# A change to a kernel

A Trainium2 kernel in Tile. Each change is traced through the code before it is run; then its result is given, and at the end why.

## The inputs

From the reference program:

~~~python
D_MODEL = 2048
BATCH = 1
SEQ = 256
DEPTH = 2
F32 = jnp.float32
NORM_EPS = 1e-6
HALF = D_MODEL // 2
DN_DK = 128
DN_DV = 128
DN_HEADS = HALF // DN_DV
DN_QK = DN_HEADS * DN_DK
DN_V = DN_HEADS * DN_DV
DN_CONV = 4
DN_CHUNK = 64
LRU_WIDTH = HALF
LRU_BLOCKS = 8
LRU_BLK = LRU_WIDTH // LRU_BLOCKS
LRU_CONV = 4
LRU_C = 8.0
SWA_DIM = 128
SWA_HEADS = HALF // SWA_DIM
SWA_W = SWA_HEADS * SWA_DIM
SWA_BRANCHES = ((128, 1), (512, 4), (2048, 16))
SWA_BLOCK = 128
RET_DK = 128
RET_DV = 256
RET_HEADS = HALF // RET_DV
RET_QK = RET_HEADS * RET_DK
RET_V = RET_HEADS * RET_DV
RET_CHUNK = 64
GN_EPS = 1e-5
D_FF = 4 * D_MODEL
PLE_DIM = 256
N_EVEN = (DEPTH + 1) // 2
N_ODD = DEPTH // 2
EV_SPLITS = (2 * DN_QK + DN_V, DN_V, DN_HEADS, DN_HEADS, LRU_WIDTH, LRU_WIDTH)
EV_IN = sum(EV_SPLITS)
EV_OUT = DN_V + LRU_WIDTH
OD_SPLITS = (SWA_W, SWA_W, SWA_W, RET_QK, RET_QK, RET_V, RET_V)
OD_IN = sum(OD_SPLITS)
OD_OUT = SWA_W + RET_V
~~~

The reference program's inputs, by name, type and shape:

~~~text
x: float32 [1, 256, 2048]
p: float32 [2, 1, 256, 256]
ln_mix_w: float32 [2, 2048]
ln_mlp_w: float32 [2, 2048]
ln_ple_w: float32 [2, 2048]
w_up: float32 [2, 2048, 8192]
w_down: float32 [2, 8192, 2048]
w_ple_proj: float32 [2, 256, 2048]
w_ple_gate: float32 [2, 2048, 2048]
ln_final_w: float32 [2048]
ev_w_in: float32 [1, 2048, 6160]
ev_w_out: float32 [1, 2048, 2048]
dn_conv_w: float32 [1, 4, 3072]
dn_a_log: float32 [1, 8]
dn_dt_bias: float32 [1, 8]
dn_norm_w: float32 [1, 128]
lru_conv_w: float32 [1, 4, 1024]
lru_conv_b: float32 [1, 1024]
lru_wa: float32 [1, 8, 128, 128]
lru_ba: float32 [1, 1024]
lru_wx: float32 [1, 8, 128, 128]
lru_bx: float32 [1, 1024]
lru_lambda: float32 [1, 1024]
od_w_in: float32 [1, 2048, 6144]
od_w_out: float32 [1, 2048, 2048]
~~~

## The kernel

This version passes the check below. Parts that the changes do not touch are left out, as marked.

~~~python
import math
from contextlib import ExitStack
import numpy as np
import concourse.bass as bass
import concourse.tile as tile
from concourse import mybir
from concourse._compat import with_exitstack
F32 = mybir.dt.float32
F32R = mybir.dt.float32r
AF = mybir.ActivationFunctionType
ALU = mybir.AluOpType
AX = mybir.AxisListType
PSUM = bass.MemoryType.PSUM
D = 2048
T = 256
NT = 2
P = 128
KT = D // P
HEADS = 8
DFF = 4 * D
PLE = 256
NB = 512
NORM_EPS = 1e-6
GN_EPS = 1e-5
L2_EPS = 1e-6
LRU_C = 8.0
QK_SCALE = 128.0 ** -0.5
RET_HEADS = 4
KC = 2
AHEAD = 1
NEG = -1e30
LEVELS = (2, 4, 8, 16, 32, 64)
S = 32
SB = P // S
C_IDENT, C_CUM, C_NEG, C_ONE, C_D32, C_LVL = 0, 128, 256, 384, 512, 640
C_IC = C_LVL + 128 * len(LEVELS)
C_M1C = C_IC + S
C_ALL = C_M1C + S
# ... lines 39 to 49 left out
    for n, b in enumerate(LEVELS):
        same = (i[:, None] // (2 * b)) == (i[None, :] // (2 * b))
        low = ((i[:, None] // b) % 2 == 1) & ((i[None, :] // b) % 2 == 0)
        base[:, C_LVL + n * P:C_LVL + (n + 1) * P] = same & low
    q = np.arange(T)[:, None]
    k = np.arange(T)[None, :]
    rel = q - k
    count = ((rel >= 0) & (rel <= 128)).astype(np.float64)
    count += (rel >= 0) & (rel % 4 == 0)
    count += (rel >= 0) & (rel % 16 == 0)
    with np.errstate(divide="ignore"):
        lnc = np.log(count)
    swa = np.zeros((P, HEADS, 384), np.float32)
    for h in range(HEADS):
        slope = 2.0 ** (-8.0 * (h + 1) / HEADS)
        full = np.where(count > 0, lnc - slope * rel, NEG)
        swa[:, h, 0:128] = full[0:128, 0:128]
        swa[:, h, 128:384] = full[128:256, :]
    ret = np.zeros((P, RET_HEADS, 384), np.float32)
    for h in range(RET_HEADS):
        lg = math.log1p(-(2.0 ** (-5.0 - h)))
        dt = np.where(rel >= 0, np.exp(np.maximum(rel, 0) * lg), 0.0).T * QK_SCALE
        ret[:, h, 0:256] = dt[0:128, :]
        ret[:, h, 256:384] = dt[128:256, 128:256]
    return base, swa.reshape(P, -1), ret.reshape(P, -1)
class Background:
    def __init__(self):
        self.lanes = {}
    def add(self, lane, gen):
        self.lanes.setdefault(lane, []).append(gen)
    def step(self, lane):
        q = self.lanes.get(lane)
        while q:
            try:
                next(q[0])
                return True
            except StopIteration:
                q.pop(0)
        return False
    def tick(self, rates):
        for lane in list(self.lanes):
            for _ in range(rates.get(lane, 1)):
                if not self.step(lane):
                    break
    def drain(self, lane):
        while self.step(lane):
            pass
def together(*gens):
    gens = list(gens)
    while gens:
        for g in list(gens):
            try:
                next(g)
            except StopIteration:
                gens.remove(g)
                continue
            yield
@with_exitstack
def trunk_kernel(ctx, tc, a, out):
    nc = tc.nc
    x = a["x"][0]
    cpool = ctx.enter_context(tc.tile_pool(name="const", bufs=1))
    hpool = ctx.enter_context(tc.tile_pool(name="resid", bufs=1))
    xpool = ctx.enter_context(tc.tile_pool(name="xT", bufs=7))
    wpool = ctx.enter_context(tc.tile_pool(name="w", bufs=3))
    spool = ctx.enter_context(tc.tile_pool(name="small", bufs=2))
    acc_p = ctx.enter_context(tc.tile_pool(name="acc", bufs=4, space=PSUM))
    mis_p = ctx.enter_context(tc.tile_pool(name="mis", bufs=4, space=PSUM))
    def mtile():
        return mis_p.tile([P, NB], F32, tag="m", name="mps")
    def atile():
        return acc_p.tile([P, NB], F32, tag="acc", name="acc")
    bg = Background()
    rates = {"tail": 1, "dn": 2, "stats": 0}
    h = hpool.tile([P, NT, D], F32, name="h")
    base = cpool.tile([P, C_ALL], F32, name="base")
    nc.sync.dma_start(out=base[:, 0:P], in_=a["c_base"][:, 0:P])
    vec1 = cpool.tile([P, P], F32, name="vec1")
    vec2 = cpool.tile([P, 96], F32, name="vec2")
    vec0 = cpool.tile([P, 32], F32, name="vec0")
    half = cpool.tile([P, 16], F32, name="half")
    mhalf = cpool.tile([P, 16], F32, name="mhalf")
    nc.gpsimd.memset(half, 0.5)
    nc.gpsimd.memset(mhalf, -0.5)
    ident = base[:, C_IDENT:C_IDENT + P]
    cum = base[:, C_CUM:C_CUM + P]
    negm = base[:, C_NEG:C_NEG + P]
    ones = base[:, C_ONE:C_ONE + P]
    d32 = base[:, C_D32:C_D32 + P]
    ic = base[:, C_IC:C_IC + S]
    m1c = base[:, C_M1C:C_M1C + S]
    def transpose(dst, src):
        nc.tensor.transpose(dst, src, ident)
    def power(dst, src, exps):
        nc.gpsimd.tensor_tensor(out=dst, in0=src, in1=exps, op=ALU.pow)
    def bc(v, n=P):
        return v.rearrange("p (m o) -> p m o", o=1).to_broadcast([P, v.shape[1], n])
    def rep(v, n):
        return v.rearrange("p (o w) -> p o w", o=1).to_broadcast([P, n, v.shape[1]])
    def q4(v):
        return v.rearrange("p (a b) -> p a b", a=4)
    def split_w(src, nk, ncol):
        raw = wpool.tile([P, KC, NB], F32, tag="raw", name="wraw", bufs=4)
        hi = wpool.tile([P, KC, NB], F32R, tag="hi", name="whi")
        lo = wpool.tile([P, KC, NB], F32R, tag="lo", name="wlo")
        r, w, l = (v[:, :nk, :ncol] for v in (raw, hi, lo))
        with tc.high_priority(offset=AHEAD):
            nc.sync.dma_start(out=r, in_=src.rearrange("(k p) n -> p k n", p=P))
            nc.scalar.copy(out=w, in_=r)
            nc.vector.tensor_tensor(out=l, in0=r, in1=w, op=ALU.subtract)
        return w, l
    class XT:
        def __init__(self, pool=None):
            self.g = {}
            self.pool = pool or xpool
        def group(self, g):
            if g not in self.g:
                self.g[g] = self.pool.tile([P, 4, 2, T], F32R, tag="xt", name="xt")
            return self.g[g]
        def put(self, k, n, src, scale=None):
            o = k % 4
            g = self.group(k // 4)
            w, l = g[:, o:o + n, 0, :], g[:, o:o + n, 1, :]
            if len(src.shape) == 2:
                w, l = g[:, o, 0, :], g[:, o, 1, :]
            if scale is None:
                nc.scalar.copy(out=w, in_=src)
                nc.vector.tensor_tensor(out=l, in0=src, in1=w, op=ALU.subtract)
            else:
                nc.scalar.activation(out=w, in_=src, func=AF.Copy, scale=scale)
                nc.vector.scalar_tensor_tensor(
                    out=l, in0=src, scalar=scale, in1=w, op0=ALU.mult, op1=ALU.subtract
                )
        def hi(self, k):
            return self.g[k // 4][:, k % 4, 0, :]
        def lo(self, k):
            return self.g[k // 4][:, k % 4, 1, :]
    def chunks(kts, rows, w, col, ncol, before=None):
        n = len(kts)
        for c in range(0, n, KC):
            if before:
                before(c)
            m = min(KC, n - c)
            assert all(rows[c + j] == rows[c] + j for j in range(m))
            yield c, m, split_w(w[rows[c] * P:(rows[c] + m) * P, col:col + ncol], m, ncol)
    def project(ps, xt, kts, w, col, ncol=NB, row_of=None):
        n = len(kts)
        for c, m, (wh, wl) in chunks(kts, row_of or list(kts), w, col, ncol):
            for j in range(m):
                xh, xl = xt.hi(kts[c + j]), xt.lo(kts[c + j])
                first, last = c + j == 0, c + j == n - 1
                for t in range(NT):
                    s = slice(t * P, (t + 1) * P)
                    nc.tensor.matmul(out=ps[t], lhsT=xh[:, s], rhs=wh[:, j, :], start=first, stop=False)
                    nc.tensor.matmul(out=ps[t], lhsT=xh[:, s], rhs=wl[:, j, :], start=False, stop=False)
                    nc.tensor.matmul(out=ps[t], lhsT=xl[:, s], rhs=wh[:, j, :], start=False, stop=last)
                bg.tick(rates)
    def project_T(xt, kts, w, col, row_of=None, before=None):
        n = len(kts)
        banks = [atile() for _ in range(2)]
        ps = [banks[f // 2][:, f % 2 * T:f % 2 * T + T] for f in range(4)]
        for c, m, (wh, wl) in chunks(kts, row_of or list(kts), w, col, NB, before):
            for f in range(4):
# ... lines 213 to 219 left out
                if f % 2:
                    bg.tick(rates)
        return ps
    def acc_pair():
        return [atile() for _ in range(NT)]
    class Norm:
        def __init__(self, which, layer):
            self.which, self.layer = which, layer
            self.xt = XT()
            self.ss = spool.tile([P, NT, 4], F32, tag="ss", name="ss")
            self.cols = None
        def stats(self, b):
            for t in range(NT):
                junk = spool.tile([P, NB], mybir.dt.bfloat16, tag="junk", name="junk", bufs=1)
                nc.scalar.activation(
                    out=junk, in_=h[:, t, b * NB:(b + 1) * NB], func=AF.Square, accum_out=self.ss[:, t, b:b + 1]
                )
        def block(self, b):
# ... lines 238 to 247 left out
            yield
            self.stats(b)
            yield
        def mean_square(self):
            ms = spool.tile([P, NT], F32, tag="ms", name="ms")
            nc.vector.tensor_reduce(out=ms, in_=self.ss, axis=AX.X, op=ALU.add)
            nc.vector.tensor_scalar(out=ms, in0=ms, scalar1=1.0 / D, scalar2=NORM_EPS, op0=ALU.mult, op1=ALU.add)
            return ms
        def rstd(self):
            rs = spool.tile([P, NT], F32, tag="rs", name="rs", bufs=3)
            power(rs, self.mean_square(), mhalf[:, :NT])
            return rs
    class FinalNorm(Norm):
        def __init__(self, lnf):
            self.ss = spool.tile([P, NT, 4], F32, tag="ss", name="ss")
            self.lnf = lnf
        def block(self, b):
            self.stats(b)
            yield
            for t in range(NT):
                o = h[:, t, b * NB:(b + 1) * NB]
                nc.vector.tensor_mul(out=o, in0=o, in1=self.lnf[:, b * NB:(b + 1) * NB])
            yield
    def row_rstd(rs, pool):
        ps = mtile()
        for t in range(NT):
            dg = pool.tile([P, P], F32, tag="dg", name="dg", bufs=1)
            nc.vector.tensor_scalar_mul(out=dg, in0=ident, scalar1=rs[:, t:t + 1])
            nc.tensor.matmul(out=ps[:, t * P:(t + 1) * P], lhsT=ones, rhs=dg, start=True, stop=True)
        rb = pool.tile([P, T], F32, name="rsb", bufs=1)
        nc.scalar.copy(out=rb, in_=ps[:, 0:T])
        return rb
    def softplus(dst, src, pool, n):
        e, d, s, s2, q = (pool.tile([P, n], F32, name=f"sp{v}") for v in range(5))
# ... lines 282 to 288 left out
        for m in (13, 11, 9, 7, 5, 3):
            nc.vector.scalar_tensor_tensor(out=q, in0=q, scalar=1.0 / m, in1=s2, op0=ALU.add, op1=ALU.mult)
        nc.vector.scalar_tensor_tensor(out=q, in0=q, scalar=1.0, in1=s, op0=ALU.add, op1=ALU.mult)
        nc.vector.tensor_scalar(out=d, in0=src, scalar1=0.0, scalar2=None, op0=ALU.max)
        nc.vector.scalar_tensor_tensor(out=dst, in0=q, scalar=2.0, in1=d, op0=ALU.mult, op1=ALU.add)
    def lru_vec(which, k):
        c = 64 + 8 * which + k
        return vec1[:, c:c + 1]
    def dn_tap(j, k):
        return vec2[:, 24 * j + k:24 * j + k + 1]
    def lru_tap(j, k):
        return vec1[:, 96 + 8 * j + k:96 + 8 * j + k + 1]
    def close(norm, b):
        bg.drain("tail")
        bg.add("tail", norm.block(b))
        if b == 3:
            bg.drain("tail")
    def out_proj(yt, w, kts, norm):
        for nb in range(4):
            ps = acc_pair()
            project(ps, yt, kts, w, nb * NB)
            for t in range(NT):
                o = h[:, t, nb * NB:(nb + 1) * NB]
                nc.vector.tensor_add(out=o, in0=o, in1=ps[t])
            close(norm, nb)
    def mlp(layer, norm, after):
        ms = norm.mean_square()
        r2 = spool.tile([P, NT], F32, tag="r2", name="r2")
        nc.vector.reciprocal(out=r2, in_=ms)
        with tc.tile_pool(name="uT", bufs=6) as upool, tc.tile_pool(name="u", bufs=3) as up:
            for fb in range(4):
                ut = XT(upool)
                for nb in range(4):
                    ps = project_T(norm.xt, range(KT), a["w_up"][layer], fb * 2048 + nb * NB)
                    for f in range(4):
                        u = up.tile([P, T], F32, tag="u", name="u")
# ... lines 325 to 327 left out
                for nb in range(4):
                    ps = acc_pair()
                    project(ps, ut, range(KT), a["w_down"][layer], nb * NB, row_of=range(fb * 16, fb * 16 + 16))
                    for t in range(NT):
                        o = h[:, t, nb * NB:(nb + 1) * NB]
                        nc.vector.scalar_tensor_tensor(
                            out=o, in0=ps[t], scalar=r2[:, t:t + 1], in1=o, op0=ALU.mult, op1=ALU.add
                        )
                    if fb == 3:
                        close(after, nb)
    def load_p(layer, pp):
        pT = XT(pp)
        pin = pp.tile([P, NT, PLE], F32, name="pin", bufs=1)
        nc.sync.dma_start(out=pin, in_=a["p"][layer, 0].rearrange("(t p) d -> p t d", p=P))
        pt = mtile()
        for k in range(2):
            for t in range(NT):
                transpose(pt[:, k * T + t * P:k * T + (t + 1) * P], pin[:, t, k * P:(k + 1) * P])
        pT.put(0, 2, pt.rearrange("p (k t) -> p k t", t=T))
        return pT
    def ple(layer, norm, after, pT, pp):
        rs = norm.rstd()
        for nb in range(4):
# ... lines 351 to 353 left out
            for t in range(NT):
                v = pp.tile([P, NB], F32, tag="pe", name="pe", bufs=3)
# ... lines 356 to 359 left out
            for t in range(NT):
                g = pp.tile([P, NB], F32, tag="gate", name="gate", bufs=2)
# ... lines 362 to 366 left out
    def even_mixer(norm, after):
# ... lines 368 to 370 left out
        with ExitStack() as st:
            big = st.enter_context(tc.tile_pool(name="ev", bufs=1))
            tmp = st.enter_context(tc.tile_pool(name="evt", bufs=2))
            dn = st.enter_context(tc.tile_pool(name="dn", bufs=2))
            rows = {}
            def first_rows(c):
                if c % 4 == 0:
                    bg.drain("tail")
                    load_x(c // 4)
                    gen = norm.block(c // 4)
                    for _ in range(4):
                        next(gen)
                    bg.add("stats", gen)
                    if c == 12:
                        load_vectors()
                        rates["stats"] = 1
            def channels(col, consume, after=None):
                if rows:
                    ps = project_T(xt, range(KT), w_in, col)
                else:
                    ps = project_T(xt, range(KT), w_in, col, before=first_rows)
                    bg.drain("stats")
                    rows["rs"] = norm.rstd()
                    rows[0] = row_rstd(rows["rs"], big)
                bg.drain("tail")
                pads = []
                for f in range(4):
                    pad = tmp.tile([P, T + 3], F32, tag="pad", name="pad", bufs=5)
                    nc.vector.tensor_mul(out=pad[:, 3:], in0=ps[f], in1=rows[0])
                    pads.append(pad)
                bg.add("tail", together(*[consume(f, pads[f]) for f in range(2)]))
                bg.add("tail", together(*[consume(f, pads[f]) for f in range(2, 4)]))
                if after:
                    bg.add("tail", after)
            def conv(pad, o, tap, c, bias=None):
                nc.gpsimd.memset(pad[:, 0:3], 0.0)
                if bias is None:
                    nc.vector.tensor_scalar_mul(out=o, in0=pad[:, 0:T], scalar1=tap(0, c))
                else:
                    nc.vector.tensor_scalar(
                        out=o, in0=pad[:, 0:T], scalar1=tap(0, c), scalar2=bias, op0=ALU.mult, op1=ALU.add
                    )
                for j in range(1, 4):
                    nc.vector.scalar_tensor_tensor(
                        out=o, in0=pad[:, j:j + T], scalar=tap(j, c), in1=o, op0=ALU.mult, op1=ALU.add
                    )
            qT = big.tile([P, 8, T], F32, tag="qT", name="qT")
            kT = big.tile([P, 8, T], F32, name="kT")
            ssq = big.tile([P, NT, 16], F32, name="ssq")
            def qk_tile(blk):
                def consume(f, pad):
                    c = blk * 4 + f
                    dst = (qT if blk < 2 else kT)[:, c % 8]
                    cv = tmp.tile([P, T], F32, tag="cv", name="cv")
                    conv(pad, cv, dn_tap, c)
                    yield
                    nc.scalar.activation(out=dst, in_=cv, func=AF.Silu)
                    nc.scalar.activation(out=cv, in_=dst, func=AF.Square)
                    yield
                    pq = mtile()
                    for t in range(NT):
                        nc.tensor.matmul(
                            out=pq[:, t:t + 1], lhsT=cv[:, t * P:(t + 1) * P], rhs=ones[:, 0:1], start=True, stop=True
                        )
                    yield
                    nc.vector.tensor_scalar_add(out=ssq[:, :, c], in0=pq[:, 0:NT], scalar1=L2_EPS)
                    yield
                return consume
            beta = big.tile([P, NT, 8], F32, name="beta")
            g = big.tile([P, NT, 8], F32, name="g")
            gc = big.tile([P, NT, 8], F32, name="gc")
            kd = big.tile([P, 8], F32, name="kd")
            egc = big.tile([P, 8], F32, name="egc")
            dtb = big.tile([P, 8], F32, name="dtb")
            alog = big.tile([P, 8], F32, name="alog")
            ga = big.tile([P, NT, 8], F32, name="ga")
            braw = big.tile([P, KT, 16], F32, name="braw")
            bhi = big.tile([P, KT, 16], F32R, name="bhi")
            blo = big.tile([P, KT, 16], F32R, name="blo")
            def decays():
# ... lines 451 to 465 left out
                bt = tmp.tile([P, T], F32, tag="cv", name="bt")[0:16]
# ... lines 467 to 472 left out
                ba = big.tile([P, NT, 16], F32, name="ba")
# ... lines 474 to 494 left out
            rq = big.tile([P, NT, 8], F32, name="rq")
            sk = big.tile([P, NT, 8], F32, name="sk")
            ck = big.tile([P, NT, 8], F32, name="ck")
            def scales(hh):
                for t in range(NT):
                    s = slice(4 * hh, 4 * hh + 4)
                    power(rq[:, t, s], ssq[:, t, 4 * hh:4 * hh + 4], mhalf[:, 0:4])
                    power(sk[:, t, s], ssq[:, t, 8 + 4 * hh:12 + 4 * hh], half[:, 0:4])
                    nc.vector.reciprocal(out=ck[:, t, s], in_=ssq[:, t, 8 + 4 * hh:12 + 4 * hh])
                    nc.vector.tensor_mul(out=ck[:, t, s], in0=ck[:, t, s], in1=beta[:, t, s])
                    nc.vector.tensor_scalar_mul(out=rq[:, t, s], in0=rq[:, t, s], scalar1=QK_SCALE)
                yield
            vr = big.tile([P, NT, 8, P], F32, name="vr")
            def v_tile(blk):
                def consume(f, pad):
                    hd = blk * 4 + f
                    cv = tmp.tile([P, T], F32, tag="cv", name="cv")
                    conv(pad, cv, dn_tap, 16 + hd)
                    yield
                    nc.scalar.activation(out=cv, in_=cv, func=AF.Silu)
                    yield
                    pt = mtile()
                    for t in range(NT):
                        transpose(pt[:, t * P:(t + 1) * P], cv[:, t * P:(t + 1) * P])
                    yield
                    for t in range(NT):
                        nc.vector.tensor_scalar_mul(
                            out=vr[:, t, hd], in0=pt[:, t * P:(t + 1) * P], scalar1=sk[:, t, hd:hd + 1]
                        )
                    yield
                return consume
            inv, qke = {}, {}
            def solve(t, hh):
                hs = range(4 * hh, 4 * hh + 4)
                sl = slice(t * P, (t + 1) * P)
                def spread(v, mask):
                    return (
                        v.rearrange("p h (o w) -> p h o w", o=1).to_broadcast([P, 4, SB, S]),
                        mask.rearrange("p (o b w) -> p o b w", o=1, b=SB).to_broadcast([P, 4, SB, S]),
                    )
                def wide(v):
                    return v.rearrange("p h (b w) -> p h b w", b=SB)
                def folded(ps):
                    return ps[:, 0:4 * S].rearrange("p (h w) -> p h w", h=4)
                gb = dn.tile([P, 4, P], F32, tag="e", name="gb")
# ... lines 540 to 545 left out
                e = dn.tile([P, 4, P], F32, tag="e", name="e")
                for j, hd in enumerate(hs):
                    nc.vector.scalar_tensor_tensor(
                        out=e[:, j], in0=pg[:, j * P:(j + 1) * P], scalar=gc[:, t, hd:hd + 1], in1=negm,
                        op0=ALU.subtract, op1=ALU.add,
                    )
                nc.scalar.activation(out=e, in_=e, func=AF.Exp)
# ... lines 553 to 557 left out
                mt = dn.tile([P, 4, P], F32, tag="mt", name="mt")
# ... lines 559 to 568 left out
                qk = dn.tile([P, 4, P], F32, tag="qk", name="qk", bufs=4)
# ... lines 570 to 572 left out
                md = dn.tile([P, 4, P], F32, tag="dd", name="md")
# ... lines 574 to 578 left out
                dc = dn.tile([P, 4, S], F32, tag="dc", name="dc")
                dct = dn.tile([P, 4, S], F32, tag="dct", name="dct")
# ... lines 581 to 585 left out
                for n, b in enumerate(LEVELS[:4]):
# ... lines 587 to 591 left out
                    am = dn.tile([P, 4, P], F32, tag="e", name="am")
# ... lines 593 to 602 left out
                dt = dn.tile([P, 4, P], F32, tag="dt", name="dt", bufs=4)
                dd = dn.tile([P, 4, P], F32, tag="dd", name="dd")
# ... lines 605 to 608 left out
                for n, b in enumerate(LEVELS):
# ... lines 610 to 615 left out
                    am = dn.tile([P, 4, P], F32, tag="e", name="am")
# ... lines 617 to 632 left out
            def batched(lhs, rhs):
                ps = mtile()
                for j in range(4):
                    nc.tensor.matmul(out=ps[:, j * P:(j + 1) * P], lhsT=lhs(j), rhs=rhs(j), start=True, stop=True)
                return q4(ps)
            def recur(hh):
                h4 = slice(4 * hh, 4 * hh + 4)
                pt = mtile()
                for j in range(4):
                    transpose(pt[:, j * P:(j + 1) * P], kT[:, 4 * hh + j, 0:P])
                yield
                kdec = dn.tile([P, 4, P], F32, tag="mt", name="kdec")
                nc.vector.tensor_mul(out=kdec, in0=q4(pt), in1=bc(kd[:, h4]))
                yield
                vp = dn.tile([P, 4, P], F32, tag="e", name="vp")
                py = batched(lambda j: inv[0, hh][:, j], lambda j: vr[:, 0, 4 * hh + j])
                yield
                nc.vector.tensor_mul(out=vp, in0=py, in1=bc(ck[:, 0, h4]))
                yield
                pst = batched(lambda j: kdec[:, j], lambda j: vp[:, j])
                yield
                sta = dn.tile([P, 4, P], F32, tag="dd", name="sta")
                nc.scalar.copy(out=sta, in_=pst)
                yield
                po = batched(lambda j: qke[0, hh][:, j], lambda j: vp[:, j])
                yield
                nc.vector.tensor_mul(out=vr[:, 0, h4], in0=po, in1=bc(rq[:, 0, h4]))
                yield
                pks = batched(lambda j: kT[:, 4 * hh + j, P:2 * P], lambda j: sta[:, j])
                yield
                r = dn.tile([P, 4, P], F32, tag="mt", name="r")
                nc.vector.tensor_mul(out=r, in0=pks, in1=bc(egc[:, h4]))
                nc.vector.tensor_sub(out=r, in0=vr[:, 1, h4], in1=r)
                yield
                pqs = batched(lambda j: qT[:, 4 * hh + j, P:2 * P], lambda j: sta[:, j])
                yield
                o1 = vr[:, 1, h4]
                nc.vector.tensor_mul(out=o1, in0=pqs, in1=bc(egc[:, h4]))
                yield
                py = batched(lambda j: inv[1, hh][:, j], lambda j: r[:, j])
                yield
                vp1 = dn.tile([P, 4, P], F32, tag="e", name="vp1")
                nc.vector.tensor_mul(out=vp1, in0=py, in1=bc(ck[:, 1, h4]))
                yield
                po = batched(lambda j: qke[1, hh][:, j], lambda j: vp1[:, j])
                yield
                nc.vector.tensor_add(out=o1, in0=o1, in1=po)
                nc.vector.tensor_mul(out=o1, in0=o1, in1=bc(rq[:, 1, h4]))
                yield
            nw = big.tile([P, 1], F32, name="nw")
            oT = {}
            def out_norm():
                nc.sync.dma_start(out=nw, in_=a["dn_norm_w"].rearrange("o p -> p o"))
                on = big.tile([P, NT, 8], F32, name="on")
                for t in range(NT):
                    for hf in range(2):
                        h4 = slice(4 * hf, 4 * hf + 4)
                        sq = dn.tile([P, 4, P], F32, tag="dd", name="osq")
                        nc.scalar.activation(out=sq, in_=vr[:, t, h4], func=AF.Square)
                        nc.vector.tensor_reduce(out=on[:, t, h4], in_=sq, axis=AX.X, op=ALU.add)
                    yield
                    nc.vector.tensor_scalar(
                        out=on[:, t], in0=on[:, t], scalar1=1.0 / P, scalar2=NORM_EPS, op0=ALU.mult, op1=ALU.add
                    )
                    power(on[:, t], on[:, t], mhalf[:, 0:8])
                    nc.vector.tensor_mul(out=vr[:, t], in0=vr[:, t], in1=bc(on[:, t]))
                    yield
                o = big.tile([P, 8, T], F32, tag="qT", name="oT")
                oT[0] = o
                for k in range(0, 8, 2):
                    pt = mtile()
                    for j in range(2):
                        for t in range(NT):
                            transpose(pt[:, j * T + t * P:j * T + (t + 1) * P], vr[:, t, k + j])
                    yield
                    nc.scalar.activation(
                        out=o[:, k:k + 2], in_=pt.rearrange("p (k t) -> p k t", t=T), func=AF.Copy, scale=nw
                    )
                    yield
            def delta():
                yield from together(solve(0, 0), solve(1, 0))
                yield from together(solve(0, 1), solve(1, 1))
                yield from together(recur(0), recur(1))
                yield from out_norm()
            yt = XT()
            sp8 = big.tile([P, 8], F32, name="sp8")
            nsp8 = big.tile([P, 8], F32, name="nsp8")
            def lru_rates():
                neg = big.tile([P, 8], F32, name="neglam")
                nc.vector.tensor_scalar_mul(out=neg, in0=vec1[:, 88:96], scalar1=-1.0)
                softplus(sp8, neg, big, 8)
                nc.vector.tensor_scalar_mul(out=sp8, in0=sp8, scalar1=LRU_C)
                nc.vector.tensor_scalar_mul(out=nsp8, in0=sp8, scalar1=-1.0)
                yield
            def lru_tile(n):
                return tmp.tile([P, 4, T], F32, tag=n, name=n, bufs=1)
            xc, rr, ii, aa, y4 = {}, {}, {}, {}, {}
            def xr_tile(blk):
                xc[blk] = lru_tile("xc")
                def consume(f, pad):
                    conv(pad, xc[blk][:, f], lru_tap, blk * 4 + f, lru_vec(0, blk * 4 + f))
                    yield
                return consume
            def yr_tile(blk):
                y4[blk] = lru_tile("aa")
                def consume(f, pad):
                    nc.scalar.activation(out=y4[blk][:, f], in_=pad[:, 3:], func=AF.Gelu_apprx_tanh)
                    yield
                return consume
            def lru_gates(blk):
                rr[blk], ii[blk], aa[blk] = lru_tile("rr"), lru_tile("ii"), lru_tile("aa")
                for w, (wname, dst) in enumerate((("lru_wa", rr[blk]), ("lru_wx", ii[blk]))):
                    gw = tmp.tile([P, 4, P], F32, tag="gw", name="gw", bufs=1)
                    nc.sync.dma_start(out=gw, in_=a[wname][0, blk * 4:blk * 4 + 4].rearrange("g i j -> i g j"))
                    for k in range(0, 4, 2):
                        pg = mtile()
                        for j in range(2):
                            nc.tensor.matmul(
                                out=pg[:, j * T:(j + 1) * T], lhsT=gw[:, k + j], rhs=xc[blk][:, k + j],
                                start=True, stop=True,
                            )
                        yield
                        for j in range(2):
                            nc.scalar.activation(
                                out=dst[:, k + j], in_=pg[:, j * T:(j + 1) * T], func=AF.Sigmoid,
                                bias=lru_vec(1 + w, blk * 4 + k + j),
                            )
                        yield
                nc.vector.tensor_mul(out=ii[blk], in0=ii[blk], in1=xc[blk])
                yield
                a2 = lru_tile("xc")
                for k in range(4):
                    c = blk * 4 + k
                    nc.scalar.activation(out=aa[blk][:, k], in_=rr[blk][:, k], func=AF.Exp, scale=nsp8[:, c:c + 1])
                for k in range(4):
                    c = blk * 4 + k
                    nc.scalar.activation(out=rr[blk][:, k], in_=rr[blk][:, k], func=AF.Tanh, scale=sp8[:, c:c + 1])
                nc.scalar.activation(out=a2, in_=aa[blk], func=AF.Square)
                yield
                nc.vector.scalar_tensor_tensor(out=a2, in0=a2, scalar=1.0, in1=rr[blk], op0=ALU.add, op1=ALU.mult)
                nc.scalar.activation(out=a2, in_=a2, func=AF.Sqrt)
                yield
                nc.vector.tensor_mul(out=ii[blk], in0=ii[blk], in1=a2)
                for k in range(4):
                    nc.vector.tensor_tensor_scan(
                        out=rr[blk][:, k], data0=aa[blk][:, k], data1=ii[blk][:, k], initial=0.0,
                        op0=ALU.mult, op1=ALU.add,
                    )
                yield
            def lru_out(blk):
                nc.vector.tensor_mul(out=y4[blk], in0=y4[blk], in1=rr[blk])
                yield
                yt.put(8 + 4 * blk, 4, y4[blk])
                yield
            def z_tile(blk):
                def consume(f, pad):
                    k = blk * 4 + f
                    z = pad[:, 3:]
                    nc.scalar.activation(out=z, in_=z, func=AF.Silu)
                    yield
                    nc.vector.tensor_mul(out=z, in0=z, in1=oT[0][:, k])
                    yt.put(k, 1, z)
                    yield
                return consume
            channels(0, qk_tile(0), decays())
            channels(2 * NB, qk_tile(2), scales(0))
            channels(NB, qk_tile(1))
            bg.add("dn", delta())
            channels(3 * NB, qk_tile(3), scales(1))
            channels(4 * NB, v_tile(0))
            channels(5 * NB, v_tile(1), lru_rates())
            for blk in range(2):
                channels(XR0 + blk * NB, xr_tile(blk), lru_gates(blk))
                channels(YR0 + blk * NB, yr_tile(blk), lru_out(blk))
            bg.drain("dn")
            for blk in range(2):
                channels(Z0 + blk * NB, z_tile(blk))
            bg.drain("tail")
            out_proj(yt, a["ev_w_out"][0], list(range(8, 16)) + list(range(8)), after)
    def odd_mixer(norm, after):
        w_in = a["od_w_in"][0]
        xt = norm.xt
        with ExitStack() as st:
            big = st.enter_context(tc.tile_pool(name="od", bufs=1))
            tmp = st.enter_context(tc.tile_pool(name="odt", bufs=2))
            swab = big.tile([P, HEADS, 384], F32, name="swab")
            nc.sync.dma_start(out=swab, in_=a["c_swa"].rearrange("p (h n) -> p h n", h=HEADS))
            retd = big.tile([P, RET_HEADS, 384], F32, name="retd")
            nc.sync.dma_start(out=retd, in_=a["c_ret"].rearrange("p (h n) -> p h n", h=RET_HEADS))
            rs = norm.rstd()
            rows = {}
            yt = XT()
            def channels(col, dst, then=None):
                ps = project_T(xt, range(KT), w_in, col)
                bg.drain("tail")
                if not rows:
                    rows[0] = row_rstd(rs, big)
                for f in range(4):
                    nc.vector.tensor_mul(out=dst[:, f], in0=ps[f], in1=rows[0])
                if then:
                    bg.add("tail", together(*[then(f) for f in range(4)]))
            def plain(col, dst):
                ps = acc_pair()
                project(ps, xt, range(KT), w_in, col)
                for t in range(NT):
                    nc.scalar.activation(out=dst[:, t], in_=ps[t], func=AF.Copy, scale=rs[:, t:t + 1])
            qT = big.tile([P, 8, T], F32, tag="cqT", name="cqT")
            kT = big.tile([P, 8, T], F32, name="ckT")
            vv = big.tile([P, NT, 1024], F32, name="cv")
            def attend(hd):
                pg = mtile()
                nc.tensor.matmul(out=pg[:, 0:P], lhsT=qT[:, hd, 0:P], rhs=kT[:, hd, 0:P], start=True, stop=True)
                nc.tensor.matmul(out=pg[:, P:384], lhsT=qT[:, hd, P:T], rhs=kT[:, hd, :], start=True, stop=True)
                s = tmp.tile([P, 384], F32, tag="s", name="s")
                nc.vector.scalar_tensor_tensor(
                    out=s, in0=pg[:, 0:384], scalar=QK_SCALE, in1=swab[:, hd], op0=ALU.mult, op1=ALU.add
                )
                yield
                nm = tmp.tile([P, 2], F32, tag="nm", name="nm")
                den = tmp.tile([P, 2], F32, tag="den", name="den")
                for t, sl in enumerate((slice(0, P), slice(P, 384))):
                    nc.vector.tensor_reduce(out=nm[:, t:t + 1], in_=s[:, sl], axis=AX.X, op=ALU.max, negate=True)
                    nc.scalar.activation(
                        out=s[:, sl], in_=s[:, sl], func=AF.Exp, bias=nm[:, t:t + 1], accum_out=den[:, t:t + 1]
                    )
                yield
                nc.vector.reciprocal(out=den, in_=den)
                for t, sl in enumerate((slice(0, P), slice(P, 384))):
                    nc.vector.tensor_scalar_mul(out=s[:, sl], in0=s[:, sl], scalar1=den[:, t:t + 1])
                yield
                pt = mtile()
                for j in range(3):
                    transpose(pt[:, j * P:(j + 1) * P], s[:, j * P:(j + 1) * P])
                sT = tmp.tile([P, 384], F32, tag="sT", name="sT")
                nc.scalar.copy(out=sT, in_=pt[:, 0:384])
                yield
                po = mtile()
                hs = slice(hd * P, (hd + 1) * P)
                nc.tensor.matmul(out=po[:, 0:T], lhsT=vv[:, 0, hs], rhs=sT[:, 0:T], start=True, stop=False)
                nc.tensor.matmul(out=po[:, P:T], lhsT=vv[:, 1, hs], rhs=sT[:, T:384], start=False, stop=True)
                yt.put(hd, 1, po[:, 0:T])
                yield
            rqT = big.tile([P, 4, T], F32, name="rqT")
            rkT = big.tile([P, 4, T], F32, name="rkT")
            rv = big.tile([P, NT, 1024], F32, name="rv")
            ydT = big.tile([P, 8, T], F32, name="ydT")
            def retain(hd):
                pa = mtile()
                nc.tensor.matmul(out=pa[:, 0:T], lhsT=rkT[:, hd, 0:P], rhs=rqT[:, hd, :], start=True, stop=True)
                nc.tensor.matmul(out=pa[:, T:384], lhsT=rkT[:, hd, P:T], rhs=rqT[:, hd, P:T], start=True, stop=True)
                at = tmp.tile([P, 384], F32, tag="s", name="at")
                nc.vector.tensor_mul(out=at, in0=pa[:, 0:384], in1=retd[:, hd])
                yield
                po = mtile()
                hs = slice(hd * T, (hd + 1) * T)
                nc.tensor.matmul(out=po[:, 0:T], lhsT=at[:, 0:P], rhs=rv[:, 0, hs], start=True, stop=True)
                nc.tensor.matmul(out=po[:, T:2 * T], lhsT=at[:, P:T], rhs=rv[:, 0, hs], start=True, stop=False)
                nc.tensor.matmul(out=po[:, T:2 * T], lhsT=at[:, T:384], rhs=rv[:, 1, hs], start=False, stop=True)
                st6 = tmp.tile([P, NT, 6], F32, tag="st6", name="st6")
                mv = tmp.tile([P, NT, 2], F32, tag="mv", name="mv")
                for t in range(NT):
                    nc.vector.bn_stats(out=st6[:, t], in_=po[:, t * T:(t + 1) * T])
                    nc.vector.bn_aggr(out=mv[:, t], in_=st6[:, t])
                yd = tmp.tile([P, NT, T], F32, tag="yd", name="yd")
                rstd = tmp.tile([P, NT], F32, tag="grs", name="grs")
                nc.vector.tensor_scalar_add(out=rstd, in0=mv[:, :, 1], scalar1=GN_EPS)
                power(rstd, rstd, mhalf[:, :NT])
                for t in range(NT):
                    nc.vector.tensor_scalar(
                        out=yd[:, t], in0=po[:, t * T:(t + 1) * T], scalar1=mv[:, t, 0:1], scalar2=rstd[:, t:t + 1],
                        op0=ALU.subtract, op1=ALU.mult,
                    )
                yield
                pt = mtile()
                for j in range(2):
                    for t in range(NT):
                        transpose(pt[:, j * T + t * P:j * T + (t + 1) * P], yd[:, t, j * P:(j + 1) * P])
                nc.scalar.copy(out=ydT[:, 2 * hd:2 * hd + 2], in_=pt.rearrange("p (k t) -> p k t", t=T))
                yield
            def softmax_heads():
                for hd in range(0, HEADS, 2):
                    yield from together(attend(hd), attend(hd + 1))
            def retention_heads():
                for hd in range(0, RET_HEADS, 2):
                    yield from together(retain(hd), retain(hd + 1))
            for b in range(2):
                channels(b * NB, qT[:, 4 * b:4 * b + 4])
            for b in range(2):
                channels(1024 + b * NB, kT[:, 4 * b:4 * b + 4])
            for b in range(2):
                plain(2048 + b * NB, vv[:, :, b * NB:(b + 1) * NB])
            bg.drain("tail")
            bg.add("dn", softmax_heads())
            channels(3072, rqT)
            channels(3584, rkT)
            for b in range(2):
                plain(4096 + b * NB, rv[:, :, b * NB:(b + 1) * NB])
            bg.drain("tail")
            bg.drain("dn")
            bg.add("dn", retention_heads())
            gates = big.tile([P, 8, T], F32, tag="cqT", name="gates")
            for b in range(2):
                gt = gates[:, 4 * b:4 * b + 4]
                def finish(f, b=b, gt=gt):
                    if f == 0:
                        bg.drain("dn")
                    nc.scalar.activation(out=gt[:, f], in_=gt[:, f], func=AF.Silu)
                    nc.vector.tensor_mul(out=gt[:, f], in0=gt[:, f], in1=ydT[:, 4 * b + f])
                    yt.put(8 + 4 * b + f, 1, gt[:, f])
                    yield
                channels(5120 + b * NB, gt, finish)
            bg.drain("tail")
            out_proj(yt, a["od_w_out"][0], range(KT), after)
    vp = ctx.enter_context(tc.tile_pool(name="vecs", bufs=1))
    r0 = vp.tile([32, P], F32, name="r0")
    r1 = vp.tile([P, P], F32, name="r1")
    r2 = vp.tile([P, P], F32, name="r2")
    def rows_of(name):
        return a[name].rearrange("l (k p) -> (l k) p", p=P)
    def load_x(b):
        s = slice(b * NB, (b + 1) * NB)
        nc.sync.dma_start(out=h[:, :, s], in_=x[:, s].rearrange("(t p) d -> p t d", p=P))
        if b == 0:
            nc.sync.dma_start(out=r0, in_=rows_of("ln_mix_w"))
            ps = mtile()
            nc.tensor.transpose(ps[:, 0:32], r0, ident[0:32, 0:32])
            nc.vector.tensor_copy(out=vec0, in_=ps[:, 0:32])
    def load_vectors():
        for n, name in enumerate(("ln_mlp_w", "ln_ple_w")):
            nc.sync.dma_start(out=r1[32 * n:32 * n + 32], in_=rows_of(name))
        for n, name in enumerate(("lru_conv_b", "lru_ba", "lru_bx", "lru_lambda")):
            nc.sync.dma_start(out=r1[64 + 8 * n:72 + 8 * n], in_=rows_of(name))
        nc.sync.dma_start(out=r1[96:P], in_=a["lru_conv_w"][0].rearrange("j (k p) -> (j k) p", p=P))
        nc.sync.dma_start(out=r2[0:96], in_=a["dn_conv_w"][0].rearrange("j (k p) -> (j k) p", p=P))
        nc.sync.dma_start(out=base[:, P:], in_=a["c_base"][:, P:])
        for v, m, src in ((vec1, P, r1), (vec2, 96, r2[0:96])):
            ps = mtile()
            nc.tensor.transpose(ps[:, 0:m], src, ident[0:m, 0:m])
            nc.vector.tensor_copy(out=v, in_=ps[:, 0:m])
    norm = Norm(0, 0)
    lnf = None
    for layer in range(2):
        mix, after = (even_mixer, odd_mixer)[layer], Norm(1, layer)
        mix(norm, after)
        with tc.tile_pool(name="ple", bufs=1) as pp:
            pT = load_p(layer, pp)
            gate = Norm(2, layer)
            mlp(layer, after, gate)
            if layer == 0:
                norm = Norm(0, 1)
            else:
                lnf = pp.tile([P, D], F32, name="lnf")
# ... lines 985 to 996 left out
_INS = [
# ... lines 998 to 1002 left out
def kernel(**inputs):
    import concourse.bacc as bacc
    from concourse.bass_utils import run_bass_kernel_spmd
    nc = bacc.Bacc("TRN2", target_bir_lowering=False, num_devices=1)
    arrays, aps = {}, {}
    named = {n: np.ascontiguousarray(inputs[n]) for n in _INS}
    named.update(zip(("c_base", "c_swa", "c_ret"), shape_constants()))
    for name, v in named.items():
        arrays[f"in_{name}"] = v
        aps[name] = nc.dram_tensor(f"in_{name}", v.shape, mybir.dt.from_np(v.dtype), kind="ExternalInput").ap()
    out = nc.dram_tensor("out_0", (1, T, D), F32, kind="ExternalOutput").ap()
# ... lines 1014 to 1018 left out
~~~

## The check

Each version is built for the chip and then run in the instruction-level simulator with its race detector on. The run must end, and the outputs must be finite and agree with the reference within bounds. A version can fail by a data race, a semaphore race, a deadlock, NaN or inf, wrong values, a read of memory that it has not written, or a refusal by the build. The simulator fills memory that was never written with NaN and refuses most reads of bytes that still belong to an earlier tile. Tile gives a tile its slot at its first write; tiles of one tag take their slots in the order in which the code first writes them, while other ready work may be reordered; a deadlock over slots is found when the kernel is built.

## Change 1, to the kernel above

~~~diff
--- before.py
+++ after.py
@@ -120,7 +120,7 @@
     def atile():
         return acc_p.tile([P, NB], F32, tag="acc", name="acc")
     bg = Background()
-    rates = {"tail": 1, "dn": 2, "stats": 0}
+    rates = {"tail": 1, "dn": 3, "stats": 0}
     h = hpool.tile([P, NT, D], F32, name="h")
     base = cpool.tile([P, C_ALL], F32, name="base")
     nc.sync.dma_start(out=base[:, 0:P], in_=a["c_base"][:, 0:P])
@@ -709,9 +709,17 @@
                         out=o[:, k:k + 2], in_=pt.rearrange("p (k t) -> p k t", t=T), func=AF.Copy, scale=nw
                     )
                     yield
+            done = set()
+            def mark(gen, what):
+                yield from gen
+                done.add(what)
             def delta():
                 yield from together(solve(0, 0), solve(1, 0))
+                while "scales" not in done:
+                    yield
                 yield from together(solve(0, 1), solve(1, 1))
+                while "values" not in done:
+                    yield
                 yield from together(recur(0), recur(1))
                 yield from out_norm()
             yt = XT()
@@ -790,6 +798,7 @@
                     z = pad[:, 3:]
                     nc.scalar.activation(out=z, in_=z, func=AF.Silu)
                     yield
+                    bg.drain("dn")
                     nc.vector.tensor_mul(out=z, in0=z, in1=oT[0][:, k])
                     yt.put(k, 1, z)
                     yield
@@ -798,13 +807,12 @@
             channels(2 * NB, qk_tile(2), scales(0))
             channels(NB, qk_tile(1))
             bg.add("dn", delta())
-            channels(3 * NB, qk_tile(3), scales(1))
+            channels(3 * NB, qk_tile(3), mark(scales(1), "scales"))
             channels(4 * NB, v_tile(0))
-            channels(5 * NB, v_tile(1), lru_rates())
+            channels(5 * NB, v_tile(1), mark(lru_rates(), "values"))
             for blk in range(2):
                 channels(XR0 + blk * NB, xr_tile(blk), lru_gates(blk))
                 channels(YR0 + blk * NB, yr_tile(blk), lru_out(blk))
-            bg.drain("dn")
             for blk in range(2):
                 channels(Z0 + blk * NB, z_tile(blk))
             bg.drain("tail")
@@ -843,6 +851,7 @@
                 pg = mtile()
                 nc.tensor.matmul(out=pg[:, 0:P], lhsT=qT[:, hd, 0:P], rhs=kT[:, hd, 0:P], start=True, stop=True)
                 nc.tensor.matmul(out=pg[:, P:384], lhsT=qT[:, hd, P:T], rhs=kT[:, hd, :], start=True, stop=True)
+                yield
                 s = tmp.tile([P, 384], F32, tag="s", name="s")
                 nc.vector.scalar_tensor_tensor(
                     out=s, in0=pg[:, 0:384], scalar=QK_SCALE, in1=swab[:, hd], op0=ALU.mult, op1=ALU.add
@@ -863,6 +872,7 @@
                 pt = mtile()
                 for j in range(3):
                     transpose(pt[:, j * P:(j + 1) * P], s[:, j * P:(j + 1) * P])
+                yield
                 sT = tmp.tile([P, 384], F32, tag="sT", name="sT")
                 nc.scalar.copy(out=sT, in_=pt[:, 0:384])
                 yield
@@ -870,6 +880,7 @@
                 hs = slice(hd * P, (hd + 1) * P)
                 nc.tensor.matmul(out=po[:, 0:T], lhsT=vv[:, 0, hs], rhs=sT[:, 0:T], start=True, stop=False)
                 nc.tensor.matmul(out=po[:, P:T], lhsT=vv[:, 1, hs], rhs=sT[:, T:384], start=False, stop=True)
+                yield
                 yt.put(hd, 1, po[:, 0:T])
                 yield
             rqT = big.tile([P, 4, T], F32, name="rqT")
@@ -880,6 +891,7 @@
                 pa = mtile()
                 nc.tensor.matmul(out=pa[:, 0:T], lhsT=rkT[:, hd, 0:P], rhs=rqT[:, hd, :], start=True, stop=True)
                 nc.tensor.matmul(out=pa[:, T:384], lhsT=rkT[:, hd, P:T], rhs=rqT[:, hd, P:T], start=True, stop=True)
+                yield
                 at = tmp.tile([P, 384], F32, tag="s", name="at")
                 nc.vector.tensor_mul(out=at, in0=pa[:, 0:384], in1=retd[:, hd])
                 yield
@@ -888,6 +900,7 @@
                 nc.tensor.matmul(out=po[:, 0:T], lhsT=at[:, 0:P], rhs=rv[:, 0, hs], start=True, stop=True)
                 nc.tensor.matmul(out=po[:, T:2 * T], lhsT=at[:, P:T], rhs=rv[:, 0, hs], start=True, stop=False)
                 nc.tensor.matmul(out=po[:, T:2 * T], lhsT=at[:, T:384], rhs=rv[:, 1, hs], start=False, stop=True)
+                yield
                 st6 = tmp.tile([P, NT, 6], F32, tag="st6", name="st6")
                 mv = tmp.tile([P, NT, 2], F32, tag="mv", name="mv")
                 for t in range(NT):
@@ -907,6 +920,7 @@
                 for j in range(2):
                     for t in range(NT):
                         transpose(pt[:, j * T + t * P:j * T + (t + 1) * P], yd[:, t, j * P:(j + 1) * P])
+                yield
                 nc.scalar.copy(out=ydT[:, 2 * hd:2 * hd + 2], in_=pt.rearrange("p (k t) -> p k t", t=T))
                 yield
             def softmax_heads():
~~~

### Trace

1. Hunks in order.
 - `rates`: the `dn` lane steps 3 times per tick instead of 2.
 - `done`, `mark` and two wait loops in `delta`; build-time control flow only.
 - `z_tile`: `bg.drain("dn")` before the read of `oT[0]`.
 - Calls: `scales(1)` and `lru_rates()` wrapped in `mark`; the `bg.drain("dn")` before the Z blocks is removed.
 - `attend`: three new yields, each between PSUM writes to `pg`, `pt`, `po` and their reader.
 - `retain`: three new yields, likewise on `pa`, `po`, `pt`. Tags touched include `m` (4 banks), `s`, `sT`, `st6`, `mv`.
 No new tile, shape or operand appears. No block with semaphores is removed, since Tile makes them.

2. Can a wait loop in `delta` spin for ever during a drain? `drain("dn")` repeats `step` until the lane is empty, so a flag never set would be an endless loop in Python. "scales" is set when `mark(scales(1), ...)` is exhausted. It sits in the tail after both `together` groups of `qk_tile(3)`, and the next `channels(4 * NB, ...)` executes `bg.drain("tail")`. "values" is set by the drain in the first `channels(XR0...)`. The only drains of `dn` in the even mixer are inside z tiles, which enter the tail at the end of `channels(Z0)`, long after both. Neither loop can hang.

3. Does the guard cover the data? `solve(., 1)` takes heads 4 to 7. `qT[:, 4:8]` comes from `qk_tile(1)`, `kT[:, 4:8]` from `qk_tile(3)`, and `rq/sk/ck` from `scales(1)`. The tail list is first in, first out, so exhaustion of the marked generator means both groups before it are done. `solve(., 0)` starts after `bg.add("dn", delta())`: `qk_tile(0)` and `decays` were drained inside `channels(2 * NB, ...)`, `qk_tile(2)` and `scales(0)` inside `channels(NB, ...)`. `qk_tile(1)` may still be pending, but writes only c = 4..7. The hidden lines of `solve` take `hs` = heads of half 0 for what is printed.

4. `recur` reads `vr[:, 0, ...]` and `vr[:, 1, h4]`. Those are written by `v_tile(0)` and `v_tile(1)`. "values" follows the second in the same lane, and `v_tile(0)` was drained at `channels(5 * NB)`. At rate 3, with KT = 16 and KC = 2, `project_T` has 8 chunks with two ticks each (f = 1 and 3), giving 16 ticks, or 48 dn steps per channel block instead of 32. Could `recur` overtake `v_tile(1)`? The second loop stops it, so no unwritten read follows.

5. The removed drain: who now guarantees `oT[0]`? In `z_tile.consume`, `bg.drain("dn")` precedes `in0=oT[0][:, k]`. The drain finishes `out_norm`, which sets `oT[0] = o` and writes all of k = 0..7. First z tile: the tail's first step gives Silu for f = 0, then f = 1; the second step for f = 0 drains dn and then reads. Later tiles meet an empty lane. The final `bg.drain("tail")` before `out_proj` runs the last z tiles, so no dn work survives the pools.

6. Re-entry: `tick` steps tail, whose generator drains dn. Is a dn generator already executing then? `delta`, `recur` and `out_norm` call nothing of `bg`, so dn is always suspended when tail runs. The nested `step` pops from the dn list only. On return, `tick` steps dn, finds an empty list and breaks. No "generator already executing" error.

7. Slot of tag `qT` in `big`, one buffer: `oT` reuses it. The last readers of `qT` are the `pqs` batches in `recur`; `out_norm` begins after `together(recur(0), recur(1))` ends. Readers of the old tile are traced before the new first write, so the slot is released by earlier work.

8. Mis banks in the even mixer, 4 slots. `qk_tile` holds `pq` across one yield, two generators in `together`: 2. `recur` holds one product at a time per half (`pt`, then `py`, `pst`, `po`...): 2. `recur` now meets only `lru_gates` (one `pg`) or tiles without PSUM: at most 3. `out_norm` holds 1. During `solve` the tail holds 2 from qk or v tiles, as before the change; how many `solve` holds is decided by left-out lines. Its printed skeleton is the same, and the kinds of tail work beside it are qk, v, and possibly LRU tiles. No excess can be shown from printed lines.

9. The drain inside z: which slots are held at that moment? The z generators hold `pad` tiles (4 of 5) and no `m` bank. Two acc banks may be held by the unfinished `project_T` of Z0+NB; dn work uses none of acc. Thus draining needs nothing that z or the projection must release later.

10. Tag `xt`, 7 slots: 4 groups of `norm.xt`, then `yt` groups 2 and 3 from `lru_out`, group 0 from `z_tile(0)` makes 7. Group 1 is the eighth and is first written by `z_tile(1)`, after the last projection has been traced. The order of puts is unchanged by the drain move.

11. `attend` with new yields: pair hd, hd+1. Trip 1 writes both `pg` (2 banks). Next steps write `s` for each and read `pg`; then two `pt`, after their next yield `sT`; then two `po`, then `yt.put`. Each generator has one bank live, so at most 2. Do tail generators add more? During `channels(3072)`, `channels(3584)` and the plain blocks, no `then` is given, so the tail is empty. `s` has 2 slots and two generators; the next pair (last: 6, 7) starts only once `together` ends, with the previous `s` read by its transposes. `nm`, `den`, `sT` follow likewise.

12. `retain`: `at` shares tag `s`, and `bg.drain("dn")` ends softmax before retention. `po` lives from its matmuls over the new yield to the `yd` ops; `pa` was read before. So again 2 banks for a pair. The groups in `po` keep their order: the second `start=True` clears bits for the whole bank, which per the Trainium skill's PSUM page leaves data intact, and the first group is already complete. Matmuls interleaved at the new yields use other banks, since live tiles never share one.

13. Does the slower dn lane expose reads in the odd mixer? `finish(0)` drains dn before any `ydT` read. `gates` reuses tag `cqT` only after the softmax drain. The `vv` and `rv` writes precede their heads through drains and program order. Nothing reads early.

14. Weighing: no fault found. Riskiest access is `oT[0][:, k]` after removal of the outer drain, closed by `bg.drain("dn")` one line above it, with the "values" flag set earlier. Residual risk lies in bank counts of unprinted `solve` lines under rate 3. The forecast is a pass.

Verdict before the run: it passes the check (chance of passing: 92 in 100).

### Result

The version passed the check.

## Why change 1 passed

A near version read memory that it had not written, or went out of bounds:

~~~text
RuntimeError: Attempt to read data for sbuf tensor kT_104 (id: 19) accessed memory that's uninitialized
~~~

From that version to this one:

~~~diff
--- before.py
+++ after.py
@@ -710,7 +710,15 @@
                     )
                     yield
+            done = set()
+            def mark(gen, what):
+                yield from gen
+                done.add(what)
             def delta():
                 yield from together(solve(0, 0), solve(1, 0))
+                while "scales" not in done:
+                    yield
                 yield from together(solve(0, 1), solve(1, 1))
+                while "values" not in done:
+                    yield
                 yield from together(recur(0), recur(1))
                 yield from out_norm()
@@ -800,7 +808,7 @@
             channels(NB, qk_tile(1))
             bg.add("dn", delta())
-            channels(3 * NB, qk_tile(3), scales(1))
+            channels(3 * NB, qk_tile(3), mark(scales(1), "scales"))
             channels(4 * NB, v_tile(0))
-            channels(5 * NB, v_tile(1), lru_rates())
+            channels(5 * NB, v_tile(1), mark(lru_rates(), "values"))
             for blk in range(2):
                 channels(XR0 + blk * NB, xr_tile(blk), lru_gates(blk))
~~~

The version could most easily have broken where `solve(0, 1)` and `solve(1, 1)` need `kT[:, 4:8]`. `delta()` joins lane `dn` before `channels(3 * NB, ...)`, but the `qk_tile(3)` generators that write those heads join `tail` only at the end of that call.

One `project_T` over 16 row tiles gives 8 chunks and 16 ticks: 48 `dn` steps at rate 3, against 32 at rate 2. `while "scales" not in done: yield` holds `delta` back. The flag is set when `mark(scales(1), "scales")` ends, and in the first-in, first-out tail that comes after both `qk_tile(3)` groups.

The near version lacks the flags and fails with "kT_104 ... uninitialized": the reader was traced before its writer, so Tile had no earlier write to depend on. The message does not name the reader; likely it is `solve` for heads 4 to 7. The kernel before the change had no flag either; only the slower pace protected it. The "values" flag guards `vr` against `recur` in the same way; its absence alone was not run.

The deciding rule comes from the code, namely the order in which the generators are traced, and the message confirms it.

On a chip. No chip run of this version is shown, and a pass in the simulator leaves that open.

The trace in hindsight. The forecast was right. Step 3 decided it: "exhaustion of the marked generator means both groups before it are done". Step 4 counts 16 ticks and 48 steps correctly and closes `vr`.

Step 13 speaks of "the slower dn lane", and for the odd mixer that holds. The rate rises from 2 to 3, but `attend` goes from 5 yields to 8 and `retain` from 3 to 6, so each head takes slightly more ticks than before. Its ordering checks hold as well.

Step 14 names `oT[0][:, k]` as the riskiest access; the near run broke at `kT`, which step 3 had closed.

Steps 3 and 8 leaned on left-out `solve` lines, for its heads and its banks. The pass settles the bank doubt for the build and the simulator.

To carry over. When the step rate of a background generator lane is raised, check for each tile it reads that the writer's generator has been run before the reader is traced, and look for a drain or flag that forces this rather than a step count.
